# A change to a kernel

A Trainium2 kernel in Tile. Each change is traced through the code before it is run; then its result is given, and at the end why.

## The inputs

From the reference program:

~~~python
D_MODEL = 1024
BATCH = 1
SEQ = 512
DEPTH = 1
DEC_BATCH = 8
DEC_SEQ = 1
PAST_LEN = 4096
PAGE_SIZE = 128
RET_HEADS = 4
RET_DK = 128
RET_DV = 128
GDN_HEADS = 4
GDN_DK = 128
GDN_DV = 128
CONV_W = 4
D_FF = 2816
CHUNK = 64
ROPE_BASE = 10000.0
EPS = 1e-6
RET_QK = RET_HEADS * RET_DK
RET_V = RET_HEADS * RET_DV
GDN_QK = GDN_HEADS * GDN_DK
GDN_V = GDN_HEADS * GDN_DV
CONV_DIM = 2 * GDN_QK + GDN_V
SPLITS = (RET_QK, RET_QK, RET_V, RET_V, CONV_DIM, GDN_V, GDN_HEADS, GDN_HEADS, D_MODEL, D_MODEL)
D_IN = sum(SPLITS)
kernel_name = "hybrid_retention_gdn_macaron_step"
_drawn_inputs = setup_inputs
def setup_inputs(seed: int = 0) -> dict:
    key = jax.random.key(seed)
    ks = iter(jax.random.split(key, 40))
    f32 = jnp.float32
    L = DEPTH
    def nrm(shape, scale):
        return scale * jax.random.normal(next(ks), shape, f32)
    def gain(n):
        return 1.0 + nrm((L, n), 0.02)
    return {
        "x_prompt": nrm((BATCH, SEQ, D_MODEL), 1.0),
        "x_sample": nrm((DEC_BATCH, DEC_SEQ, D_MODEL), 1.0),
        "state_ret": nrm((L, DEC_BATCH, RET_HEADS, RET_DK, RET_DV), 0.1),
        "state_gdn": nrm((L, DEC_BATCH, GDN_HEADS, GDN_DK, GDN_DV), 0.1),
        "state_conv": nrm((L, DEC_BATCH, CONV_W - 1, CONV_DIM), 1.0),
        "ffn1_pre_g": gain(D_MODEL),
        "ffn1_post_g": gain(D_MODEL),
        "ffn1_w_gate": nrm((L, D_MODEL, D_FF), D_MODEL ** -0.5),
        "ffn1_w_up": nrm((L, D_MODEL, D_FF), D_MODEL ** -0.5),
        "ffn1_w_down": nrm((L, D_FF, D_MODEL), D_FF ** -0.5),
        "mix_pre_g": gain(D_MODEL),
        "mix_post_g": gain(D_MODEL),
        "w_in": nrm((L, D_MODEL, D_IN), D_MODEL ** -0.5),
        "ret_norm_g": gain(RET_V),
        "gdn_conv_w": nrm((L, CONV_W, CONV_DIM), CONV_W ** -0.5),
        "gdn_a_log": jnp.log(jax.random.uniform(next(ks), (L, GDN_HEADS), f32, 1.0, 16.0)),
        "gdn_dt_bias": nrm((L, GDN_HEADS), 0.5),
        "gdn_norm_g": gain(GDN_DV),
        "w_ret_branch": nrm((L, RET_V, D_MODEL), RET_V ** -0.5),
        "w_gdn_branch": nrm((L, GDN_V, D_MODEL), GDN_V ** -0.5),
        "w_out": nrm((L, D_MODEL, D_MODEL), D_MODEL ** -0.5),
        "ffn2_pre_g": gain(D_MODEL),
        "ffn2_post_g": gain(D_MODEL),
        "ffn2_w_gate": nrm((L, D_MODEL, D_FF), D_MODEL ** -0.5),
        "ffn2_w_up": nrm((L, D_MODEL, D_FF), D_MODEL ** -0.5),
        "ffn2_w_down": nrm((L, D_FF, D_MODEL), D_FF ** -0.5),
    }
def setup_inputs(seed=0):
    import zlib
    import numpy as np
    out = dict(_drawn_inputs(seed))
    spreads = {}
    factors = {'ffn1_post_g': 3.809,
     'mix_post_g': 10.763,
     'ret_norm_g': 19.582,
     'gdn_norm_g': 25.565,
     'ffn2_pre_g': 17.769,
     'ffn2_post_g': 34.286}
    for name, (base, spread) in spreads.items():
        noise = np.random.default_rng([zlib.crc32(name.encode()), seed]).standard_normal(out[name].shape)
        drawn = base * np.exp(spread * noise) if base else spread * noise
        out[name] = __import__('jax').numpy.asarray(drawn.astype(out[name].dtype))
    for name, factor in factors.items():
        out[name] = (out[name] * factor).astype(out[name].dtype)
    return out
~~~

## The kernel

This version passes the check below. Parts that the changes do not touch are left out, as marked.

~~~python
import numpy as np
import concourse.bass as bass
import concourse.tile as tile
from concourse import mybir
from contextlib import ExitStack
F32 = mybir.dt.float32
F32R = mybir.dt.float32r
AF = mybir.ActivationFunctionType
ALU = mybir.AluOpType
AX = mybir.AxisListType
PSUM = bass.MemoryType.PSUM
DRAM = bass.MemoryType.DRAM
P = 128
D = 1024
KD = D // P
SEQ = 512
DEC = 8
TOK = SEQ + DEC
FF = 2816
KF = FF // P
H = 4
NCH = SEQ // P
CONV_W = 4
# ... lines 24 to 34 stand in the diff
RQ, RK, RV, RG, CQ, CK, CV, GZ, GR, GG, GAB = range(11)
def proj_order():
    order = [(GAB, 0)]
    for group in ((CK, CQ, CV), (RQ, RK, RV), (RG,), (GZ,)):
        order += [(kind, h) for h in range(H) for kind in group]
    for kind in (GR, GG):
        order += [(kind, m) for m in range(KD)]
    return order
def units():
# ... lines 44 to 50 stand in the diff
            n = len(proj_order()) - 2 * KD
            out += [("win", i, 0, 8) for i in range(n)]
            for i in range(n, n + 2 * KD, 2):
# ... lines 54 to 68 stand in the diff
        self.sm = pool("small", bufs=8)
        self.ps = pool("ps", bufs=8, space=PSUM)
# ... lines 71 to 82 stand in the diff
        self.share_split = False
        self.hold = False
        self.now = 0
    def spawn(self, gen):
        self.tasks.append([self.now, gen])
    def tick(self):
        self.now += 1
        self.prefetch()
        for t in list(self.tasks):
            if t[0] <= self.now:
                try:
                    t[0] = self.now + (next(t[1]) or 1)
                except StopIteration:
                    self.tasks.remove(t)
    def finish(self):
        while self.tasks:
            self.tick()
    def name(self, s):
        self.n += 1
# ... lines 102 to 111 stand in the diff
    def const(self, name, shape):
        return self.cpool.tile(list(shape), F32, name=self.name(name))
    def bank(self, name):
# ... lines 115 to 150 stand in the diff
        self.prefetch()
# ... lines 152 to 173 stand in the diff
        count = 0
        steps = [None] * len(jobs)
        for hf in range(2):
            n = HALVES[hf][1]
            ps = [None] * len(jobs)
            order = [(j, s) for j in range(len(jobs)) for s in range(size)]
            if by_k:
                order = [(j, s) for s in range(size) for j in range(len(jobs))]
            for j, s in order:
                if steps[j] is None:
                    steps[j] = [(w, i, k) for w, ks in jobs[j]() for i, k in enumerate(ks)]
                w, i, k = steps[j][s]
                while len(xs[hf]) <= k:
                    self.tick()
# ... lines 188 to 228 stand in the diff
    def square_sum(self, acc, src, hf, first, eng):
        nc = self.nc
        n = HALVES[hf][1]
        if first:
            nc.scalar.activation(acc, src, AF.Square)
        else:
            sq = self.work("s", n)
# ... lines 236 to 248 stand in the diff
            self.square(k, 0, nc.scalar)
            yield 1
        while len(xs[1]) < KD:
            yield 1
        self.prefetch(True, 1)
        cut = 4
        for k in range(KD):
            self.square(k, 1, nc.gpsimd if k < cut else nc.scalar)
        self.prefetch(True, 1)
        for k in range(1, cut):
            for z in (0, cut):
# ... lines 260 to 290 stand in the diff
            ts = []
# ... lines 292 to 330 stand in the diff
                ws.append((self.next_unit(), range(k, k + cnt)))
# ... lines 332 to 337 stand in the diff
        self.staged([job] * held, sum(pieces), xin, "dn", lambda j, hf, ps: evac(KD - held + j, hf, ps), False)
        return xs, r
    def two_first(self, xs, name, by_k):
        banks = [[None, None], [None, None]]
# ... lines 342 to 381 stand in the diff
        warm = c.tile([P, 1], F32, name="warm")
        nc.gpsimd.memset(warm, 0.0)
# ... lines 384 to 391 stand in the diff
        nc.gpsimd.memset(self.mhalf, -0.5)
# ... lines 393 to 412 stand in the diff
            xs[0] += [self.split_x(k + z, 0, V_G1PRE) for z in range(2)]
        self.split(1, [slice(k, k + 2) for k in range(0, KD, 2)])
        xs[1] += [self.split_x(k, 1, V_G1PRE) for k in range(KD)]
# ... lines 416 to 422 stand in the diff
                if k:
                    add_eng.tensor_tensor(acc, acc, self.sq[k][:, c0 : c0 + n], ALU.add)
# ... lines 425 to 440 stand in the diff
        self.kcol = c.tile([P, H], F32, name="kcol")
        nc.sync.dma_start(out=self.kcol, in_=a["ret_col"])
        def positions():
            self.cos = sl("cos", (P, TOK))
            self.sin = sl("sin", (P, TOK))
            nc.sync.dma_start(out=self.cos, in_=a["rope"][:, 0, :])
            nc.sync.dma_start(out=self.sin, in_=a["rope"][:, 1, :])
            self.dT = sl("dT", (P, H, P))
            nc.sync.dma_start(out=self.dT, in_=a["ret_d"])
# ... lines 450 to 456 stand in the diff
        self.eye4 = sl("eye4", (P, 4, 32))
        nc.sync.dma_start(out=self.eye4, in_=a["eye4"])
        nc.sync.dma_start(out=self.cdec[:, :, 0:PAD, :], in_=a["sconv"])
        self.cprm = c.tile([P, 12, PAD], F32, name="cprm")
# ... lines 461 to 466 left out
        self.gcol = None
        self.dec_done = set()
        tiles, gate, lead = {}, {}, {}
# ... lines 470 to 517 left out
        for kind, h in proj_order()[: -2 * KD]:
            project(kind, h)
        yx, part = [[], []], []
        for out, g in ((RG, GR), (GZ, GG)):
            for m in range(0, KD, 2):
                project(g, m)
                project(g, m + 1)
                if m == 0:
                    while any((out, h) not in self.oparts for h in range(H)) or out not in self.dec_done:
                        self.tick()
                    self.finish_decode(out)
                    ox = [[self.ohl[out, h, hf] for h in range(H)] for hf in range(2)]
                hi, lo = self.next_unit()
                for z in range(2):
                    ks = slice(z * H, (z + 1) * H)
# ... lines 533 to 545 stand in the diff
                )
            return
# ... lines 548 to 560 stand in the diff
            nc.vector.scalar_tensor_tensor(
                out=yl[:, cs], in0=t, scalar=0.5, in1=yh[:, cs].bitcast(F32), op0=ALU.mult, op1=ALU.subtract
            )
            yx[hf].append((yh[:, cs], yl[:, cs]))
    def tr(self, out, in_):
        p = in_.shape[0]
# ... lines 567 to 573 stand in the diff
        nc, c = self.nc, self.cpool
        yield 4
        pt = self.bank("gt")
        for i in range(NCH):
            self.tr(pt[:, i * 8 : i * 8 + 8], rows[0:8, i * P : (i + 1) * P])
        self.tr(pt[0:DEC, 32:40], rows[0:8, SEQ:TOK])
# ... lines 580 to 583 left out
        dt = self.vec[:, V_DT : V_DT + H]
        ptv = pt[:, 0:40].rearrange("p (c g) -> p c g", g=8)
        nc.vector.tensor_tensor(ga[:, 0:4, :], ptv[:, 0:4, 0:4], dt.unsqueeze(1).to_broadcast([P, 4, H]), ALU.add)
# ... lines 587 to 593 left out
        nc.scalar.activation(gb, gb, AF.Exp, scale=-1.0)
# ... lines 595 to 624 left out
        self.gcol = c.tile([P, NCH, H], F32, name="gcol")
# ... lines 626 to 633 left out
    def decays(self, h):
        nc = self.nc
        pb = self.bank("gbc")
# ... lines 637 to 643 left out
        for i in range(NCH):
            nc.vector.scalar_tensor_tensor(
                out=dt[:, i, :],
                in0=pb[:, i * P : (i + 1) * P],
                scalar=self.gcol[:, i, h : h + 1],
                in1=self.negm,
                op0=ALU.subtract,
                op1=ALU.add,
# ... lines 652 to 654 left out
        nc.vector.tensor_tensor(e, pb.rearrange("p (c i) -> p c i", i=P)[:, :, P - 1], self.gcol[:, :, h], ALU.subtract)
        nc.scalar.activation(e, e, AF.Exp)
        return eg, dt
    def conv(self, ps, kind, h):
        nc = self.nc
# ... lines 660 to 670 stand in the diff
        nc.scalar.activation(acc, cin[:, 0:SEQ], AF.Copy, scale=w[:, 0:1])
        for j in range(1, CONV_W):
            nc.vector.scalar_tensor_tensor(
                out=acc, in0=cin[:, j : j + SEQ], scalar=w[:, j : j + 1], in1=acc, op0=ALU.mult, op1=ALU.add
            )
        self.spawn(self.silu_later(acc))
        return acc
    def silu_later(self, t):
        yield 5
        self.nc.scalar.activation(t, t, AF.Silu)
# ... lines 681 to 687 stand in the diff
            nc.vector.tensor_tensor(t[0:64], ps[hf][64:128], self.sin[0:64, c0 : c0 + n], ALU.mult)
            nc.vector.tensor_tensor(t[64:128], ps[hf][0:64], self.sin[64:128, c0 : c0 + n], ALU.mult)
            nc.vector.tensor_tensor(o, o, t, ALU.add)
        nc.gpsimd.tensor_copy(self.rdec[:, 0 if kind == RQ else 1, h, :], out[:, SEQ:TOK])
        return out
    def bc(self, col):
        return col.unsqueeze(2).to_broadcast([P, NCH, P])
    def transposed(self, src):
        pt = self.bank("tr")
# ... lines 697 to 704 left out
        nc.scalar.activation(kd, self.transposed(k), AF.Copy, scale=self.kcol[:, h : h + 1])
# ... lines 706 to 751 left out
    def gdn_head(self, h, q, k, v):
# ... lines 753 to 773 left out
        tt = nc.vector.tensor_tensor
# ... lines 775 to 823 left out
        for i in range(NCH):
# ... lines 825 to 832 left out
            pu = self.bank("pu")
# ... lines 834 to 862 left out
    def inverse(self, AT, out, eng):
        nc, a = self.nc, self.a
        sl = self.slot
        NB = P // 32
        s1 = self.dram.tile([NB, NCH, 32, 32], F32, tag="s1", name=self.name("s1"), bufs=2)
# ... lines 868 to 890 left out
        s2 = self.dram.tile([NB, NCH, 32, 32], F32, tag="s2", name=self.name("s2"), bufs=2)
# ... lines 892 to 905 left out
        pair = [(slice(p * 64, p * 64 + 32), slice(p * 64 + 32, p * 64 + 64)) for p in range(2)]
# ... lines 907 to 940 left out
    def finish_head(self, kind, h, sg):
# ... lines 942 to 946 left out
        nc.vector.tensor_copy(sgd, sg[:, SEQ:TOK])
        src = self.ro if kind == RG else self.go
        while src[h] is None:
            yield 1
        yield 6
        g = self.vec[:, V_RNORM + h : V_RNORM + h + 1] if kind == RG else self.vec[:, V_GNORM : V_GNORM + 1]
        pt = self.transposed(src[h].rearrange("p c i -> p (c i)"))
        hi = self.slot("oh", (P, TOK), F32R)
        lo = self.slot("ol", (P, TOK), F32R)
        f = sg[:, 0:SEQ]
        nc.vector.scalar_tensor_tensor(out=f, in0=pt, scalar=g, in1=f, op0=ALU.mult, op1=ALU.mult)
        nc.scalar.copy(hi[:, 0:SEQ], f)
# ... lines 959 to 965 stand in the diff
        self.nc.tensor.matmul(ps[:, 0:n], self.ones, src, start=True, stop=True)
        return ps[:, 0:n]
    def rsqrt(self, src, n, scale, name, out):
        nc = self.nc
        ps = self.bank("cs")
        nc.tensor.matmul(ps[0:n, 0:1], src, self.ones[:, 0:1], start=True, stop=True)
        m = self.small(name, [P, 1])
        nc.vector.tensor_scalar(m[0:n], ps[0:n, 0:1], scale, EPS, ALU.mult, ALU.add)
        r = self.small(name, [P, 1])
        nc.gpsimd.tensor_tensor(r[0:n], m[0:n], self.mhalf[0:n], ALU.pow)
        yield 5
        pb = self.bank("cb")
# ... lines 978 to 989 left out
    def state_update(self, rows, k, src, decay, out):
        nc = self.nc
        for i in range(8):
            h, b0 = i // 2, 4 * (i % 2)
            rb = self.slot("rb", (P, 4, P))
# ... lines 995 to 1011 left out
    def state_products(self, src, rhs, n):
        nc = self.nc
        acc = self.cpool.tile([P, 32 * n], F32, name=self.name("sp"))
# ... lines 1015 to 1024 left out
    def decode_ret(self):
        nc, c = self.nc, self.cpool
        q, k, v = (self.rdec[:, i] for i in range(3))
        ks = c.tile([P, H, DEC], F32, name="rks")
# ... lines 1029 to 1032 left out
        acc = self.prod
# ... lines 1034 to 1042 left out
        sq = self.small("rsq", [P, 32])
# ... lines 1044 to 1054 left out
    def decode_gdn(self):
# ... lines 1056 to 1060 left out
        acc, tmp = both[:, 0], both[:, 1]
        w = self.vec[:, V_CONV : V_CONV + 48].rearrange("p (t j) -> p t j", j=CONV_W)
        tt = nc.vector.tensor_tensor
# ... lines 1064 to 1070 left out
        sq = self.small("gsq", [P, 64])
# ... lines 1072 to 1087 left out
        u = c.tile([P, H, DEC], F32, name="gu")
# ... lines 1089 to 1096 left out
        sq = self.small("gosq", [P, H, DEC])
# ... lines 1098 to 1109 left out
    def finish_decode(self, kind):
        nc = self.nc
        on = self.on_dec_r if kind == RG else self.on_dec_g
        for h in range(H):
            hi, lo, g = self.oparts[kind, h]
# ... lines 1115 to 1133 left out
    for kind, h in proj_order():
# ... lines 1135 to 1209 left out
~~~

## The check

Each version is built for the chip and then run in the instruction-level simulator with its race detector on. The run must end, and the outputs must be finite and agree with the reference within bounds. A version can fail by a data race, a semaphore race, a deadlock, NaN or inf, wrong values, a read of memory that it has not written, or a refusal by the build. The simulator fills memory that was never written with NaN and refuses most reads of bytes that still belong to an earlier tile. Tile gives a tile its slot at its first write; tiles of one tag take their slots in the order in which the code first writes them, while other ready work may be reordered; a deadlock over slots is found when the kernel is built.

## Change 1, to the kernel above

~~~diff
--- before.py
+++ after.py
@@ -24,11 +24,17 @@
 PAST = 4096
 EPS = 1e-6
 DK_SCALE = 128 ** -0.5
-HALVES = ((0, 256, 2, 128), (256, 264, 3, 88))
+HC = TOK // 2
+HALVES = ((0, HC), (HC, HC))
+PIECES, PW = 4, HC // 4
+KH = KD // 2
 PAD = CONV_W - 1
 TURN = 48
 WARM = 9
-RAW_BUFS, SPLIT_BUFS, AHEAD = 2, 5, 2
+RAW_BUFS, SPLIT_BUFS, AHEAD = 2, 9, 2
+SLOTS = 68
+PLAIN = 2
+SPLIT_H = 10
 V_G1PRE, V_G1POST, V_MPRE, V_MPOST, V_G2PRE, V_G2POST = 0, 8, 16, 24, 32, 40
 V_RNORM, V_GNORM, V_CONV, V_ALOG, V_DT = 48, 52, 53, 101, 105
 V_COLS = 109
@@ -44,7 +50,10 @@
     out = []
     for f in (1, 2):
         for m in range(KF):
-            out += [(f"gu{f}", 2 * m, 0, 8), (f"gu{f}", 2 * m + 1, 0, 8)]
+            if m < PLAIN:
+                out += [(f"gu{f}", 2 * m, 0, 8), (f"gu{f}", 2 * m + 1, 0, 8)]
+            else:
+                out += [("seven", f, m, i) for i in range(7)]
         for d in range(KD):
             out += [(f"dn{f}", d, 0, 8), (f"dn{f}", d, 8, 15), (f"dn{f}", d, 15, 22)]
         if f == 1:
@@ -54,15 +63,14 @@
                 out += [("win", i, 0, 8), ("win", i + 1, 0, 8), ("wbr", (i - n) // 2, 0, 8)]
             out += [("wo", m, 0, 8) for m in range(KD)]
     return out
+SEVEN = ((0, "B11"), (1, "B21"), (0, "T2"), (2, "T3"), (0, "T1"), (2, "T4"), (0, "B22"))
 class Kernel:
     def __init__(self, ctx, tc, a):
         self.tc, self.nc, self.a = tc, tc.nc, a
         nc = tc.nc
         pool = lambda name, **kw: ctx.enter_context(tc.tile_pool(name=name, **kw))
         self.cpool = pool("const", bufs=1)
-        self.xpool = pool("resid", bufs=1)
-        self.xs = pool("xs", bufs=32)
-        self.big = pool("big", bufs=44)
+        self.big = pool("big", bufs=SLOTS)
         self.raw = pool("raw", bufs=RAW_BUFS)
         self.whl = pool("whl", bufs=SPLIT_BUFS)
         self.wk = pool("wk", bufs=2)
@@ -71,12 +79,21 @@
         self.dram = pool("scratch", bufs=1, space=DRAM)
         self.n = 0
         self.unit_list = units()
+        self.group, g = [], -1
+        for u in self.unit_list:
+            g += u[0] != "seven" or u[3] == 0
+            self.group.append(g)
+        self.group.append(g + 1)
+        self.first_of = {}
+        for j, g in enumerate(self.group):
+            self.first_of.setdefault(g, j)
         kinds = [u[0] for u in self.unit_list]
-        self.on_pool = {kinds.index(u) + n for u in ("win", "gu2") for n in (3, 4)}
+        self.on_pool = {kinds.index("win") + n for n in (3, 4)} | {kinds.index("gu2") + 3}
         self.urgent = {kinds.index("win") + 2, kinds.index("gu2") + 2}
         self.loaded = {}
         self.split_done = {}
         self.raw_next = self.split_next = self.use_next = 0
+        self.slots_used = 0
         self.freed = []
         self.ahead = 0
         self.tasks = []
@@ -102,10 +119,8 @@
         return f"{s}_{self.n}"
     def slot(self, name, shape=(P, TOK), dt=F32):
         return self.big.tile(list(shape), dt, tag="b", name=self.name(name))
-    def half(self, name, n, dt=F32):
-        return self.xs.tile([P, n], dt, tag="x", name=self.name(name))
     def work(self, tag, n):
-        bufs = {"t": 3, "s": 2, "u": 2}.get(tag, 1)
+        bufs = {"t": 3, "s": 3, "u": 3, "v": 2}.get(tag, 1)
         return self.wk.tile([P, n], F32, tag=tag, name=self.name(tag), bufs=bufs)
     def small(self, name, shape):
         return self.sm.tile(list(shape), F32, tag="s", name=self.name(name))
@@ -115,36 +130,73 @@
         return self.ps.tile([P, 512], F32, tag="p", name=self.name(name))
     def dbank(self, name, n):
         return self.bank(name)[:, 0:n]
-    def load_to(self, i):
-        while self.raw_next < min(i, len(self.unit_list)):
-            kind, m, k0, k1 = self.unit_list[self.raw_next]
-            t = self.raw.tile([P, k1 - k0, P], F32, tag="raw", name=self.name("raw"))
-            if self.raw_next:
-                self.nc.sync.dma_start(out=t, in_=self.a[kind][m, :, k0:k1, :])
+    def load_to(self, j):
+        nc, a = self.nc, self.a
+        while self.raw_next < min(self.group[min(j, len(self.unit_list))] + RAW_BUFS, self.group[-1]):
+            u = self.unit_list[self.first_of[self.raw_next]]
+            if u[0] == "seven":
+                w, m = a[f"gu{u[1]}"], u[2]
+                t = self.raw.tile([P, KD, P], F32, tag="raw", name=self.name("raw"))
+                s1, s3, a22 = (self.slot(x, (P, KH, P)) for x in ("s1", "s3", "a22"))
+                nc.sync.dma_start(out=t, in_=w[2 * m])
+                nc.sync.dma_start(out=s1, in_=w[2 * m + 1, :, 0:KH])
+                nc.sync.dma_start(out=s3, in_=w[2 * m, :, 0:KH])
+                nc.sync.dma_start(out=a22, in_=w[2 * m + 1, :, KH:KD])
+                nc.gpsimd.dma_start(out=s1, in_=w[2 * m + 1, :, KH:KD], accum_op=ALU.add)
+                nc.gpsimd.dma_start(out=s3, in_=w[2 * m + 1, :, 0:KH], accum_op=ALU.add)
+                t = [t[:, 0:KH], t[:, KH:KD], None, s3, s1, a22, None]
+            else:
+                kind, m, k0, k1 = u
+                t = self.raw.tile([P, k1 - k0, P], F32, tag="raw", name=self.name("raw"))
+                nc.sync.dma_start(out=t, in_=a[kind][m, :, k0:k1, :])
             self.loaded[self.raw_next] = t
             self.raw_next += 1
+    def cost(self, j):
+        return 1 if self.unit_list[j][0] == "seven" else 2
     def prefetch(self, force=False, most=9):
         if self.hold and not force:
             return
         free = SPLIT_BUFS + sum(1 for t in self.freed if force or t + 2 <= self.now)
         last = self.split_next + most
-        while self.split_next < min(self.use_next + self.ahead, free, last, len(self.unit_list)):
+        while self.split_next < min(last, len(self.unit_list)):
             j = self.split_next
+            seven = self.cost(j) == 1
+            if j >= self.use_next + (8 if seven and self.ahead else self.ahead) or self.slots_used + self.cost(j) > free:
+                break
+            if seven:
+                self.split_seven(j)
+            else:
+                nk = self.unit_list[j][3] - self.unit_list[j][2]
+                self.split(j, [slice(z, z + 2) for z in range(0, nk, 2)] if j in self.urgent else [slice(0, nk)])
+            self.load_to(self.split_next)
+    def started(self, j):
+        self.split_next += 1
+        self.slots_used += self.cost(j)
+    def split(self, j, parts):
+        if j not in self.split_done:
+            self.load_to(j)
             nk = self.unit_list[j][3] - self.unit_list[j][2]
-            self.split(j, [slice(z, z + 2) for z in range(0, nk, 2)] if j in self.urgent else [slice(0, nk)])
-            self.load_to(self.split_next + RAW_BUFS)
-    def split(self, j, parts):
-        self.load_to(j + 1)
-        if j not in self.split_done:
-            nk = self.unit_list[j][3] - self.unit_list[j][2]
-            self.split_done[j] = tuple(self.whl.tile([P, nk, P], F32R, tag=t, name=self.name("w" + t)) for t in ("hi", "lo"))
-            self.split_next += 1
-        t = self.loaded[j]
+            self.split_done[j] = tuple(self.whl.tile([P, nk, P], F32R, tag="w", name=self.name("w" + t)) for t in ("hi", "lo"))
+            self.started(j)
+        t = self.loaded[self.group[j]]
         hi, lo = self.split_done[j]
         eng = self.nc.gpsimd if j in self.on_pool or self.share_split and j % 2 else self.nc.vector
         for ks in parts:
             self.nc.scalar.copy(hi[:, ks], t[:, ks])
             eng.tensor_tensor(lo[:, ks], t[:, ks], hi[:, ks].bitcast(F32), ALU.subtract)
+    def split_seven(self, j):
+        nc = self.nc
+        self.load_to(j)
+        i = self.unit_list[j][3]
+        t = self.loaded[self.group[j]]
+        if t[i] is None:
+            t[i] = self.slot("s2" if i == 2 else "s4", (P, KH, P))
+            nc.vector.tensor_tensor(t[i], t[4] if i == 2 else t[2], t[0] if i == 2 else t[1], ALU.add)
+        w = self.whl.tile([P, 2, KH, P], F32R, tag="w", name=self.name("w7"))
+        self.split_done[j] = (w[:, 0], w[:, 1])
+        self.started(j)
+        nc.scalar.copy(w[:, 0], t[i])
+        nc.vector.tensor_tensor(w[:, 1], t[i], w[:, 0].bitcast(F32), ALU.subtract)
     def next_unit(self):
         i = self.use_next
         self.use_next += 1
@@ -152,22 +204,26 @@
         if i not in self.split_done:
             self.prefetch(True)
         return self.split_done.pop(i)
-    def passes(self, w, k, xhl, half, ps, first, last):
+    def release(self, n=2):
+        self.freed += [self.now] * n
+    def passes(self, w, k, xhl, ps, first, last, more=False):
         hi, lo = w
         xh, xl = xhl
         mm = self.nc.tensor.matmul
-        mm(ps, hi[:, k, :], xh, start=first, stop=False)
-        mm(ps, hi[:, k, :], xl, start=False, stop=False)
-        mm(ps, lo[:, k, :], xh, start=False, stop=last)
+        mm(ps, hi[:, k, :], xh, start=first, stop=False, skip_group_check=more)
+        mm(ps, hi[:, k, :], xl, start=False, stop=False, skip_group_check=more)
+        mm(ps, lo[:, k, :], xh, start=False, stop=last, skip_group_check=more)
     def product(self, ws, xs, name, release=1):
-        ps = [self.dbank(name, n) for _, n, _, _ in HALVES]
+        ps = [self.dbank(name, n) for _, n in HALVES]
         steps = [(w, i, k) for w, ks in ws for i, k in enumerate(ks)]
         last = len(steps) - 1
         for s, (w, i, k) in enumerate(steps):
             for hf in range(2):
-                self.passes(w, i, xs[hf][k], hf, ps[hf], s == 0, s == last)
+                while len(xs[hf]) <= k:
+                    self.tick()
+                self.passes(w, i, xs[hf][k], ps[hf], s == 0, s == last)
             if s == last or steps[s + 1][0] is not w:
-                self.freed += [self.now] * release
+                self.release(2 * release)
             self.tick()
         return ps
     def staged(self, jobs, size, xs, name, done, by_k):
@@ -188,41 +244,46 @@
                 if ps[j] is None:
                     ps[j] = self.dbank(name, n)
                 last = s == size - 1
-                self.passes(w, i, xs[hf][k], hf, ps[j], s == 0, last)
+                self.passes(w, i, xs[hf][k], ps[j], s == 0, last)
                 if hf and (last or steps[j][s + 1][0] is not w):
-                    self.freed.append(self.now)
+                    self.release()
                 count += 1
                 if count % 2 == 0:
                     self.tick()
                 if last:
                     done(j, hf, ps[j])
-    def root(self, ps, w, n, scale):
+    def root(self, ps, n, scale, plus=None):
         m = self.small("ms", [P, n])
-        self.nc.vector.tensor_scalar(m[0:w], ps[0:w, 0:n], scale, EPS, ALU.mult, ALU.add)
+        if plus is None:
+            self.nc.vector.tensor_scalar(m[0:PW], ps[0:PW, 0:n], scale, EPS, ALU.mult, ALU.add)
+        else:
+            self.nc.vector.scalar_tensor_tensor(out=m[0:PW], in0=ps[0:PW, 0:n], scalar=scale, in1=plus, op0=ALU.mult, op1=ALU.add)
         r = self.small("rs", [P, n])
-        self.nc.gpsimd.tensor_tensor(r[0:w], m[0:w], self.mhalf[0:w].to_broadcast([w, n]), ALU.pow)
-        return r
-    def spread(self, out, col, w):
-        self.nc.tensor.matmul(out, col.to_broadcast([w, P]), self.ident[0:w, 0:w], start=True, stop=True)
-    def rstd(self, acc, hf, scale, wait):
-        nc = self.nc
-        _, n, pieces, w = HALVES[hf]
+        self.nc.gpsimd.tensor_tensor(r[0:PW], m[0:PW], self.mhalf[0:PW].to_broadcast([PW, n]), ALU.pow)
+        return m, r
+    def sums(self, ps, acc, n):
+        for c in range(n):
+            self.nc.tensor.matmul(ps[0:PW, c : c + 1], acc[:, c * PW : (c + 1) * PW], self.ones[:, 0:1], start=True, stop=True)
+    def spread(self, r):
+        pb = self.bank("rb")
+        for c in range(PIECES):
+            self.nc.tensor.matmul(
+                pb[:, c * PW : (c + 1) * PW], r[0:PW, c : c + 1].to_broadcast([PW, P]), self.ident[0:PW, 0:PW], start=True, stop=True
+            )
+        return pb[:, 0:HC]
+    def rstd(self, acc, scale, wait, plus):
         ps = self.bank("ss")
-        for c in range(pieces):
-            nc.tensor.matmul(ps[0:w, c : c + 1], acc[:, c * w : (c + 1) * w], self.ones[:, 0:1], start=True, stop=True)
-        r = self.root(ps, w, pieces, scale)
+        self.sums(ps, acc, PIECES)
+        _, r = self.root(ps, PIECES, scale, plus)
         yield wait
-        pb = self.bank("rb")
-        for c in range(pieces):
-            self.spread(pb[:, c * w : (c + 1) * w], r[0:w, c : c + 1], w)
-        return pb[:, 0:n]
+        return self.spread(r)
     def split_x(self, k, hf, gcol):
         nc = self.nc
-        c0, n, _, _ = HALVES[hf]
+        c0, n = HALVES[hf]
         x = self.x[k][:, c0 : c0 + n]
         g = self.vec[:, gcol + k : gcol + k + 1]
-        hi = self.half("xh", n, F32R)
-        lo = self.half("xl", n, F32R)
+        t = self.slot("xhl", (P, 2, n), F32R)
+        hi, lo = t[:, 0], t[:, 1]
         nc.scalar.activation(hi, x, AF.Copy, scale=g)
         nc.vector.scalar_tensor_tensor(out=lo, in0=x, scalar=g, in1=hi.bitcast(F32), op0=ALU.mult, op1=ALU.subtract)
         return hi, lo
@@ -236,13 +297,13 @@
             nc.scalar.activation(sq, src, AF.Square)
             eng.tensor_tensor(acc, acc, sq, ALU.add)
     def square(self, k, hf, eng):
-        c0, n, _, _ = HALVES[hf]
+        c0, n = HALVES[hf]
         x, out = self.x[k][:, c0 : c0 + n], self.sq[k][:, c0 : c0 + n]
         if eng is self.nc.scalar:
             eng.activation(out, x, AF.Square)
         else:
             eng.tensor_tensor(out, x, x, ALU.mult)
-    def pre_rms(self, xs, r):
+    def pre_rms(self, xs, r, plus):
         nc = self.nc
         self.sq = sq = [self.slot("sq") for _ in range(KD)]
         for k in range(KD):
@@ -260,31 +321,32 @@
                 nc.vector.tensor_tensor(sq[z], sq[z], sq[z + k], ALU.add)
         nc.vector.tensor_tensor(sq[0], sq[0], sq[cut], ALU.add)
         yield 10
-        yield from self.inverse_rms(sq[0], r)
+        yield from self.inverse_rms(sq[0], r, plus)
         self.hold = False
-    def inverse_rms(self, acc, r):
-        nc = self.nc
-        pieces, w = 5, TOK // 5
+    def inverse_rms(self, acc, r, plus):
+        nc = self.nc
         ps = self.bank("ss")
-        for c in range(pieces):
-            nc.tensor.matmul(ps[0:w, c : c + 1], acc[:, c * w : (c + 1) * w], self.ones[:, 0:1], start=True, stop=True)
-        s = self.root(ps, w, pieces, 1.0 / D)
+        self.sums(ps, acc, 2 * PIECES)
+        m, s = self.root(ps, 2 * PIECES, 1.0 / D)
+        if plus is not None:
+            nc.vector.tensor_scalar(plus[0:PW], m[0:PW], EPS, None, ALU.mult)
         yield 2
         out = self.wk.tile([P, TOK], F32, tag="rb", name=self.name("rb"), bufs=1)
-        pb = self.bank("rb")
-        for c in range(4):
-            self.spread(pb[:, c * w : (c + 1) * w], s[0:w, c : c + 1], w)
-        self.spread(ps[:, 8 : 8 + w], s[0:w, 4:5], w)
-        nc.scalar.copy(out[:, 0 : 4 * w], pb[:, 0 : 4 * w])
-        nc.vector.tensor_copy(out[:, 4 * w : TOK], ps[:, 8 : 8 + w])
-        for hf, (c0, n, _, _) in enumerate(HALVES):
+        for hf, (c0, n) in enumerate(HALVES):
+            pb = self.spread(s[:, hf * PIECES : (hf + 1) * PIECES])
+            if hf:
+                nc.vector.tensor_copy(out[:, c0 : c0 + n], pb)
+            else:
+                nc.scalar.copy(out[:, c0 : c0 + n], pb)
+        for hf, (c0, n) in enumerate(HALVES):
             r[hf] = out[:, c0 : c0 + n]
-    def post(self, y, acc, hf, gnext, xs, r):
-        nc = self.nc
-        c0, n, _, _ = HALVES[hf]
+    def post(self, y, acc, hf, gnext, xs, r, plus, plus_next):
+        nc = self.nc
+        c0, n = HALVES[hf]
+        cs = slice(c0, c0 + n)
         self.hold = gnext is not None
         yield 1
-        r2 = yield from self.rstd(acc, hf, 1.0 / D, 2 if gnext is None else 3)
+        r2 = yield from self.rstd(acc, 1.0 / D, 2 if gnext is None else 3, plus and plus[0:PW, hf * PIECES : (hf + 1) * PIECES])
         if gnext is None:
             r2s = self.work("u", n)
             nc.scalar.copy(r2s, r2)
@@ -292,39 +354,40 @@
             for i in range(KD + 1):
                 if i < KD:
                     alone = i in (1, 4)
-                    ts.append(self.half("t", n))
-                    (nc.gpsimd if alone else nc.vector).tensor_tensor(ts[i], y[hf][i], r2s if alone else r2, ALU.mult)
+                    ts.append(self.slot("t", (P, n)))
+                    (nc.gpsimd if alone else nc.vector).tensor_tensor(ts[i], y[i][:, cs], r2s if alone else r2, ALU.mult)
                 if i:
                     k = i - 1
-                    xk = self.x[k][:, c0 : c0 + n]
+                    xk = self.x[k][:, cs]
                     (nc.gpsimd if k in (1, 4, 6) else nc.vector).tensor_tensor(xk, xk, ts[k], ALU.add)
-                    nc.sync.dma_start(out=self.a["yT"][:, k, c0 : c0 + n], in_=xk)
+                    nc.sync.dma_start(out=self.a["yT"][:, k, cs], in_=xk)
                 yield 1
             return
         if hf:
-            self.spawn(self.pre_rms(xs, r))
+            self.spawn(self.pre_rms(xs, r, plus_next))
         lag = 2
         for k in range(KD + lag):
             if k < KD:
                 t = self.work("t", n)
-                nc.vector.tensor_tensor(t, y[hf][k], r2, ALU.mult)
-                xk = self.x[k][:, c0 : c0 + n]
+                nc.vector.tensor_tensor(t, y[k][:, cs], r2, ALU.mult)
+                xk = self.x[k][:, cs]
                 nc.gpsimd.tensor_tensor(xk, xk, t, ALU.add)
             if k >= lag:
                 xs[hf].append(self.split_x(k - lag, hf, gnext))
             yield 1
-    def down(self, xin, pieces, gpost, gnext, store, held):
-        nc = self.nc
-        y = [[], []]
-        acc = [self.work(f"acc{hf}", HALVES[hf][1]) for hf in range(2)]
+    def down(self, xin, pieces, gpost, gnext, held, plus=None, plus_next=None, x_from=None):
+        nc = self.nc
+        y = []
+        acc = [self.work(f"acc{hf}", HC) for hf in range(2)]
         xs, r = [[], []], [None, None]
         def evac(d, hf, ps):
-            t = store(HALVES[hf][1])
+            if len(y) <= d:
+                y.append(self.slot("y"))
+            c0, n = HALVES[hf]
             self.square_sum(acc[hf], ps, hf, d == 0, nc.vector)
-            nc.vector.tensor_scalar(t, ps, gpost[:, d : d + 1], None, ALU.mult)
-            y[hf].append(t)
+            nc.vector.tensor_scalar(y[d][:, c0 : c0 + n], ps, gpost[:, d : d + 1], None, ALU.mult)
             if d == KD - 1:
-                self.spawn(self.post(y, acc[hf], hf, gnext, xs, r))
+                self.spawn(self.post(y, acc[hf], hf, gnext, xs, r, plus, plus_next))
         def job():
             ws, k = [], 0
             for cnt in pieces:
@@ -332,6 +395,10 @@
                 k += cnt
             return ws
         for d in range(KD - held):
+            if d == 2 and x_from is not None:
+                self.x = [self.slot("x") for _ in range(KD)]
+                for k in range(KD):
+                    nc.sync.dma_start(out=self.x[k], in_=x_from[:, k, :])
             ps = self.product(job(), xin, "dn")
             for hf in range(2):
                 evac(d, hf, ps[hf])
@@ -342,40 +409,144 @@
         early = self.slot("early")
         def done(j, hf, ps):
             if j == 0:
-                c0, n, _, _ = HALVES[hf]
+                c0, n = HALVES[hf]
                 self.nc.scalar.copy(early[:, c0 : c0 + n], ps)
                 ps = early[:, c0 : c0 + n]
             banks[j][hf] = ps
         self.staged([lambda: [(self.next_unit(), range(KD))]] * 2, KD, xs, name, done, by_k)
         return banks
-    def ffn(self, xs, r, gpost, gnext, by_k=True):
-        nc = self.nc
+    def token_factors(self, xs, gcol, F):
+        nc = self.nc
+        while len(xs[1]) < KD:
+            yield 1
+        yield 4
+        for k in range(KH):
+            b = [self.slot("xg"), self.slot("xg")]
+            for z in range(2):
+                kk = k + z * KH
+                nc.scalar.activation(b[z], self.x[kk], AF.Copy, scale=self.vec[:, gcol + kk : gcol + kk + 1])
+            b11, b12 = b[0][:, 0:HC], b[0][:, HC:TOK]
+            b21, b22 = b[1][:, 0:HC], b[1][:, HC:TOK]
+            ta, tb = self.slot("ta", (P, 2, HC)), self.slot("tb", (P, 2, HC))
+            tt = nc.vector.tensor_tensor
+            tt(ta[:, 0], b11, b12, ALU.subtract)
+            tt(ta[:, 1], b12, b22, ALU.subtract)
+            tt(tb[:, 0], ta[:, 1], b11, ALU.subtract)
+            tt(tb[:, 1], tb[:, 0], b21, ALU.add)
+            yield 1
+            for t, names in ((ta, ("T1", "T3")), (tb, ("T2", "T4"))):
+                hi, lo = self.slot("th", (P, 2, HC), F32R), self.slot("tl", (P, 2, HC), F32R)
+                nc.scalar.copy(hi, t)
+                tt(lo, t, hi.bitcast(F32), ALU.subtract)
+                for z in range(2):
+                    F[names[z]].append((hi[:, z], lo[:, z]))
+            F["B11"].append(xs[0][k])
+            F["B21"].append(xs[0][k + KH])
+            F["B22"].append(xs[1][k + KH])
+            yield 2
+        F["done"] = True
+    def seven(self, F, name, at):
+        banks = [None] * 3
+        for i, (b, tokens) in enumerate(SEVEN):
+            w = self.next_unit()
+            new = banks[b] is None
+            if new:
+                banks[b] = self.dbank(name, HC)
+            n = len(F[tokens])
+            for k in range(n):
+                self.passes(w, k, F[tokens][k], banks[b], new and k == 0, k == n - 1, not new)
+                if k % 2:
+                    self.tick()
+            self.release(1)
+            at(i, banks)
+    def ffn(self, xs, r, gpre, gpost, gnext, plus, plus_next, x_from):
+        nc = self.nc
+        tt = nc.vector.tensor_tensor
         hx = [[], []]
+        hs = []
+        F = {x: [] for x in ("B11", "B21", "B22", "T1", "T2", "T3", "T4")}
+        def split_h(h):
+            hh = self.slot("hh", (P, TOK), F32R)
+            hl = self.slot("hl", (P, TOK), F32R)
+            nc.scalar.copy(hh, h)
+            yield 1
+            tt(hl, h, hh.bitcast(F32), ALU.subtract)
+            for hf, (c0, n) in enumerate(HALVES):
+                hx[hf].append((hh[:, c0 : c0 + n], hl[:, c0 : c0 + n]))
         def hidden(pg, pu):
             while r[0] is None or r[1] is None:
                 self.tick()
-            hh = self.slot("hh", (P, TOK), F32R)
-            hl = self.slot("hl", (P, TOK), F32R)
-            for hf, (c0, n, _, _) in enumerate(HALVES):
+            h = self.slot("h")
+            for hf, (c0, n) in enumerate(HALVES):
                 t = self.work("t", n)
-                nc.vector.tensor_tensor(t, pg[hf], r[hf], ALU.mult)
+                tt(t, pg[hf], r[hf], ALU.mult)
                 s = self.work("s", n)
                 nc.scalar.activation(s, t, AF.Silu)
-                u = self.work("u", n)
-                nc.vector.tensor_tensor(u, pu[hf], r[hf], ALU.mult)
-                nc.vector.tensor_tensor(u, u, s, ALU.mult)
-                nc.scalar.copy(hh[:, c0 : c0 + n], u)
-                nc.vector.tensor_tensor(hl[:, c0 : c0 + n], u, hh[:, c0 : c0 + n].bitcast(F32), ALU.subtract)
-                hx[hf].append((hh[:, c0 : c0 + n], hl[:, c0 : c0 + n]))
-        held = self.two_first(xs, "g", by_k)
-        for m in range(1, KF):
+                tt(h[:, c0 : c0 + n], pu[hf], s, ALU.mult)
+            self.spawn(split_h(h))
+        def pair(m):
+            h = self.slot("h")
+            v = {}
+            def end(a):
+                t = self.work("t", HC)
+                tt(t, a, r[1], ALU.mult)
+                s = self.work("s", HC)
+                nc.scalar.activation(s, t, AF.Silu)
+                yield 1
+                tt(h[:, HC:TOK], v["c22"], s, ALU.mult)
+                if m < SPLIT_H:
+                    yield 1
+                    yield from split_h(h)
+                else:
+                    hs.append(h)
+            def at(i, banks):
+                a, b, c = banks
+                if i == 0:
+                    v["p1"] = self.work("u", HC)
+                    nc.scalar.copy(v["p1"], a)
+                elif i == 1:
+                    t = v["t"] = self.work("t", HC)
+                    tt(t, v["p1"], b, ALU.add)
+                    tt(t, t, r[0], ALU.mult)
+                elif i == 2:
+                    v["s"] = self.work("s", HC)
+                    v["u"] = self.work("u", HC)
+                    nc.scalar.activation(v["s"], v["t"], AF.Silu)
+                    nc.scalar.copy(v["u"], a)
+                elif i == 3:
+                    v["q"] = self.work("u", HC)
+                    nc.scalar.copy(v["q"], c)
+                elif i == 4:
+                    v["c22"] = self.work("v", HC)
+                    tt(v["c22"], v["q"], a, ALU.subtract)
+                elif i == 5:
+                    t = self.work("t", HC)
+                    tt(t, c, v["u"], ALU.subtract)
+                    tt(h[:, 0:HC], t, v["s"], ALU.mult)
+                else:
+                    self.spawn(end(a))
+            self.seven(F, "sv", at)
+        self.spawn(self.token_factors(xs, gpre, F))
+        held = self.two_first(xs, "g", True)
+        for m in range(1, PLAIN):
             pg = self.product([(self.next_unit(), range(KD))], xs, "g")
             pu = self.product([(self.next_unit(), range(KD))], xs, "u")
             if held:
                 hidden(*held)
                 held = None
             hidden(pg, pu)
-        return self.down(hx, (8, 7, 7), gpost, gnext, lambda n: self.half("y", n), 1)
+        while "done" not in F:
+            self.tick()
+        for m in range(PLAIN, KF):
+            pair(m)
+        def late():
+            while len(hx[1]) < SPLIT_H or len(hs) < KF - SPLIT_H:
+                yield 1
+            for h in hs:
+                yield from split_h(h)
+                yield 1
+        self.spawn(late())
+        return self.down(hx, (8, 7, 7), gpost, gnext, 1, plus, plus_next, x_from)
     def run(self):
         nc, a = self.nc, self.a
         c = self.cpool
@@ -384,8 +555,7 @@
         nc.scalar.activation(warm, warm, AF.Silu)
         self.vec = c.tile([P, V_COLS], F32, name="vec")
         nc.sync.dma_start(out=self.vec, in_=a["vec"])
-        x = self.xpool.tile([P, KD, TOK], F32, name="x")
-        self.x = [x[:, k, :] for k in range(KD)]
+        self.x = [self.slot("x") for _ in range(KD)]
         self.ones = c.tile([P, P], F32, name="ones")
         nc.gpsimd.memset(self.ones, 1.0)
         self.mhalf = c.tile([P, 1], F32, name="mhalf")
@@ -393,20 +563,16 @@
         ps = self.bank("warm")
         for i in range(WARM):
             nc.tensor.matmul(ps[:, 0:P], self.ones, self.ones, start=True, stop=True)
-        self.load_to(1)
-        for k in range(0, KD, 2):
-            ks = slice(k, k + 2)
-            nc.sync.dma_start(out=self.loaded[0][:, ks], in_=a["gu1"][0, :, ks, :])
-            nc.sync.dma_start(out=x[:, ks, 0:256], in_=a["xT"][:, ks, 0:256])
-        self.load_to(2)
-        for k in range(0, KD, 4):
-            nc.sync.dma_start(out=x[:, k : k + 4, 256:TOK], in_=a["xT"][:, k : k + 4, 256:TOK])
+        self.load_first()
+        for k in range(KD):
+            nc.sync.dma_start(out=self.x[k][:, HC:TOK], in_=a["xT"][:, k, HC:TOK])
         self.cst = c.tile([P, 3, P], F32, name="cst")
         nc.sync.dma_start(out=self.cst, in_=a["cst"])
         self.ident, self.triu, self.negm = (self.cst[:, i, :] for i in range(3))
         self.gh = c.tile([P, 16], F32, name="gh")
         nc.vector.tensor_scalar(self.gh[:, 0:8], self.vec[:, V_G1POST : V_G1POST + 8], 0.5, None, ALU.mult)
         nc.vector.tensor_scalar(self.gh[:, 8:16], self.vec[:, V_G2POST : V_G2POST + 8], 0.5, None, ALU.mult)
+        plus1, plus2 = self.const("plus1", [P, 2 * PIECES]), self.const("plus2", [P, 2 * PIECES])
         xs, r = [[], []], [None, None]
         for k in range(0, KD, 2):
             self.split(0, [slice(k, k + 2)])
@@ -416,7 +582,7 @@
         self.split(2, [slice(0, KD)])
         self.sq = [self.slot("sq") for _ in range(KD)]
         for hf, (sq_eng, add_eng) in enumerate(((nc.gpsimd, nc.gpsimd), (nc.scalar, nc.vector))):
-            c0, n, _, _ = HALVES[hf]
+            c0, n = HALVES[hf]
             acc = self.sq[0][:, c0 : c0 + n]
             for k in range(KD):
                 self.square(k, hf, sq_eng)
@@ -425,16 +591,35 @@
         self.ahead = AHEAD
         def begin():
             yield 23
-            yield from self.inverse_rms(self.sq[0], r)
+            yield from self.inverse_rms(self.sq[0], r, plus1)
         self.spawn(begin())
-        xs, r = self.ffn(xs, r, self.gh[:, 0:8], V_MPRE, False)
-        xs, r = self.mixer(xs, r)
-        self.ffn(xs, r, self.gh[:, 8:16], None)
+        xs, r = self.ffn(xs, r, V_G1PRE, self.gh[:, 0:8], V_MPRE, plus1, None, a["xT"])
+        xs, r = self.mixer(xs, r, plus2)
+        x2 = self.dram.tile([P, KD, TOK], F32, name="x2")
+        def keep():
+            while len(xs[1]) < KD:
+                yield 1
+            for k in range(KD):
+                nc.gpsimd.dma_start(out=x2[:, k, :], in_=self.x[k])
+                yield 1
+        self.spawn(keep())
+        self.ffn(xs, r, V_G2PRE, self.gh[:, 8:16], None, plus2, None, x2)
         self.finish()
+    def load_first(self):
+        nc, a = self.nc, self.a
+        t = self.raw.tile([P, KD, P], F32, tag="raw", name=self.name("raw"))
+        self.loaded[0] = t
+        self.raw_next = 1
+        for k in range(0, KD, 2):
+            ks = slice(k, k + 2)
+            nc.sync.dma_start(out=t[:, ks], in_=a["gu1"][0, :, ks, :])
+            for z in (k, k + 1):
+                nc.sync.dma_start(out=self.x[z][:, 0:HC], in_=a["xT"][:, z, 0:HC])
+        self.load_to(0)
     def evac_r(self, out, ps, r, off=0):
-        for hf, (c0, n, _, _) in enumerate(HALVES):
+        for hf, (c0, n) in enumerate(HALVES):
             self.nc.vector.tensor_tensor(out[:, off + c0 : off + c0 + n], ps[hf], r[hf], ALU.mult)
-    def mixer(self, xs, r):
+    def mixer(self, xs, r, plus_next):
         nc, a, c = self.nc, self.a, self.cpool
         sl = self.slot
         self.r = r
@@ -450,7 +635,7 @@
             self.grow = sl("grow", (P, H, P))
             nc.sync.dma_start(out=self.grow, in_=a["ret_row"])
             yield 8
-            for hf, (c0, n, _, _) in enumerate(HALVES):
+            for hf, (c0, n) in enumerate(HALVES):
                 for t in (self.cos, self.sin):
                     nc.gpsimd.tensor_tensor(t[:, c0 : c0 + n], t[:, c0 : c0 + n], r[hf], ALU.mult)
         self.cdec = sl("cdec", (P, 12, CONV_W, DEC))
@@ -533,13 +718,13 @@
                     ps = self.product([((hi[:, ks, :], lo[:, ks, :]), range(H))], ox, "br", z)
                     self.spawn(self.branch(g, m + z, gate.pop((g, m + z)), ps, part, yx))
         self.share_split = False
-        return self.down(yx, (8,), self.vec[:, V_MPOST : V_MPOST + 8], V_G2PRE, lambda n: self.half("m", n), 3)
+        return self.down(yx, (8,), self.vec[:, V_MPOST : V_MPOST + 8], V_G2PRE, 3, None, plus_next)
     def branch(self, g, m, gate, ps, part, yx):
         nc = self.nc
         yield 1
         if g == GR:
             part.append(self.slot("yr", (P, TOK)))
-            for hf, (c0, n, _, _) in enumerate(HALVES):
+            for hf, (c0, n) in enumerate(HALVES):
                 cs = slice(c0, c0 + n)
                 nc.vector.scalar_tensor_tensor(
                     out=part[m][:, cs], in0=gate[:, cs], scalar=1.0, in1=ps[hf], op0=ALU.add, op1=ALU.mult
@@ -548,13 +733,13 @@
         yh = self.slot("yh", (P, TOK), F32R)
         yl = self.slot("yl", (P, TOK), F32R)
         ts = []
-        for hf, (c0, n, _, _) in enumerate(HALVES):
+        for hf, (c0, n) in enumerate(HALVES):
             cs = slice(c0, c0 + n)
             ts.append(self.work("t", n))
             nc.vector.scalar_tensor_tensor(out=ts[hf], in0=gate[:, cs], scalar=1.0, in1=ps[hf], op0=ALU.add, op1=ALU.mult)
             nc.gpsimd.tensor_tensor(ts[hf], ts[hf], part[m][:, cs], ALU.add)
         yield 3
-        for hf, (c0, n, _, _) in enumerate(HALVES):
+        for hf, (c0, n) in enumerate(HALVES):
             cs = slice(c0, c0 + n)
             t = ts[hf]
             nc.scalar.activation(yh[:, cs], t, AF.Copy, scale=0.5)
@@ -567,7 +752,7 @@
         self.nc.tensor.transpose(out, in_, self.ident[0:p, 0:p])
     def gate_rows(self, ps):
         rows = self.slot("rows", (P, TOK))
-        for hf, (c0, n, _, _) in enumerate(HALVES):
+        for hf, (c0, n) in enumerate(HALVES):
             self.nc.vector.tensor_tensor(rows[0:8, c0 : c0 + n], ps[hf][0:8], self.r[hf][0:8], ALU.mult)
         return rows
     def gates(self, rows):
@@ -660,11 +845,11 @@
         i = {CQ: 0, CK: 4, CV: 8}[kind] + h
         cin = self.slot("cin", (P, PAD + SEQ))
         nc.vector.memset(cin[:, 0:PAD], 0.0)
-        for hf in range(2):
-            nc.vector.tensor_tensor(
-                cin[:, PAD + 256 * hf : PAD + 256 * hf + 256], ps[hf][:, 0:256], self.r[hf][:, 0:256], ALU.mult
-            )
-        nc.vector.tensor_tensor(self.cdec[:, i, PAD, :], ps[1][:, 256:264], self.r[1][:, 256:264], ALU.mult)
+        for hf, (c0, n) in enumerate(HALVES):
+            n = min(n, SEQ - c0)
+            nc.vector.tensor_tensor(cin[:, PAD + c0 : PAD + c0 + n], ps[hf][:, 0:n], self.r[hf][:, 0:n], ALU.mult)
+        new = slice(SEQ - HC, HC)
+        nc.vector.tensor_tensor(self.cdec[:, i, PAD, :], ps[1][:, new], self.r[1][:, new], ALU.mult)
         nc.gpsimd.tensor_copy(self.cprm[:, i, :], cin[:, SEQ : SEQ + PAD])
         acc = self.slot("cv", (P, SEQ))
         w = self.vec[:, V_CONV + 4 * i : V_CONV + 4 * i + 4]
@@ -681,7 +866,7 @@
     def rope(self, ps, kind, h):
         nc = self.nc
         out = self.slot("rp", (P, TOK))
-        for hf, (c0, n, _, _) in enumerate(HALVES):
+        for hf, (c0, n) in enumerate(HALVES):
             t = self.work("u", n)
             o = out[:, c0 : c0 + n]
             nc.vector.tensor_tensor(o, ps[hf], self.cos[:, c0 : c0 + n], ALU.mult)
@@ -959,7 +1144,7 @@
         nc.vector.tensor_tensor(lo[:, 0:SEQ], f, hi[:, 0:SEQ].bitcast(F32), ALU.subtract)
         self.sgd[kind, h] = sgd
         self.oparts[kind, h] = (hi, lo, g)
-        for hf, (c0, n, _, _) in enumerate(HALVES):
+        for hf, (c0, n) in enumerate(HALVES):
             self.ohl[kind, h, hf] = (hi[:, c0 : c0 + n], lo[:, c0 : c0 + n])
     def column_sums(self, src, n):
         ps = self.bank("cs")
~~~

### Trace

1. The hunks in order.
- Constants: `HALVES` becomes two spans of 260, with `PIECES, PW = 4, 65`. `SPLIT_BUFS` is 9, `SLOTS` 68.
- `units`: FFN blocks m>=2 become seven units each; `SEVEN` maps a product to a bank (0 to 2) and a token factor.
- Pools: `resid` and `xs` go; `big` grows to 68; `whl` has one tag "w". Tag "s" has 3 bufs, "u" 3, "v" 2.
- `load_to` works by group, with accumulating DMAs into `s1` and `s3`; `prefetch` counts `whl` slots.
- `passes` gains `skip_group_check`; `root`, `sums`, `spread`, `rstd`, `inverse_rms` use 65-token pieces and `plus`.
- `post`/`down`: full-width `y` slots, and x reloaded at d==2.
- `token_factors`, `seven`, `pair`, `late` are new. `run` adds `load_first`, `x2`, `keep`; `conv` is re-split.

2. Space. `big` adds 24*2080 = 49920 bytes. Removed are 32*1056 = 33792, 8*2080 = 16640 and one 4096-byte `whl` buffer, 54528 in all. Four more work tiles of 1040 (1056 if padded to 32) add at most 4224, and `plus1`/`plus2` 64. The net is about -240 bytes or lower, so it fits wherever the passing version did.

3. Is the seven-product algebra right? Name the gate blocks A11, A12 and the up blocks A21, A22. `load_to` gives s1 = A21+A22 and s3 = A11+A21. `split_seven` gives s2 = s1+A11 and s4 = s2+A12. `token_factors` gives T1 = B11-B12, T3 = B12-B22, T2 = B12-B22-B11, T4 = T2+B21.
   - Gate, first half: p1 + bank1 = A11B11+A12B21. Correct.
   - Up, first half, `tt(t, c, v["u"], ALU.subtract)`: s3T3+A22T4-A11B11-s2T2. The B11 coefficient is -A22-A11+s2 = A21; B21 has A22; B12 has s3+A22-s2 = 0; B22 has -s3-A22+s2 = 0. Correct.
   - Up, second half, q - a: s3T3-A11B11-s2T2-s1T1. B11: -A11+s2-s1 = 0; B12: s3-s2+s1 = A21; B22: -s3+s2 = A22. Correct.
   - Gate, second half: A11B11+s2T2+s1T1+s4B22. B11: A11-s2+s1 = 0; B12: s2-s1 = A11; B22: -s2+s4 = A12. Correct.

4. Bank 0 is read after products 0, 2, 4 and 6 and accumulated between reads. Only product 0 has `start`; later ones pass `new and k == 0` = False. The Trainium skill's PSUM page says reads do not alter the written bits and that a synchronised read of a partial sum is allowed. Tile serializes same-bank accesses of two engines. Bank 2 opens with its own start at i=3 and continues at i=5. Every DVE instruction in `at` has at most one PSUM input.

5. Accumulating DMAs: is `s1` complete before the add, and is the engine legal? `nc.sync.dma_start(out=s1,...)` then `nc.gpsimd.dma_start(... accum_op=ALU.add)` write the same tile, so Tile makes the second wait. The DMA page restricts accumulation to GpSimd, which is the issuer. Shapes are [P,4,128] on both sides, fp32.

6. Missing r on the up factor: h is not multiplied by r, so the down output is y/r. Post norm then needs EPS/r². `plus` is `m*EPS` with m = mean+EPS = 1/r², and `root` forms ps/D + plus. Columns 0..3 and 4..7 of eight 65-token sums match hf 0 and 1. `plus1` goes to FFN1; the mixer's `pre_rms` writes `plus2`, read by FFN2's post.

7. Group indices. Units 0..3 are groups 0..3, m=2 is group 4. `load_first` fills group 0 and `load_to(0)` group 1; `split(1)` loads group 2 after all of group 0's splits are traced, so two raw buffers suffice. For sevens, splitting i=6 of group g moves `split_next` to g+1 and loads g+2, after the last read of g's raw tile.

8. `whl` slots. Units 0..2 take 6, unit 3 makes 8, the first seven 9. A `dn` job takes three units, 6 slots, and earlier ones are released before the next job. `slots_used + cost > free` ensures that the matmuls freeing a slot are already traced. `release=z` in `branch` products frees 0 then 2. No unit can be missing at `pop`.

9. Do 68 "b" slots deadlock? In the late pairs: retained xhl are 8 (hf 0) + 4 (B22) = 12; th/tl are 4*4 = 16; hh/hl for m<10 are 20. That makes 48. When group m=21's three tiles are loaded, code stands near m=18, with h10..h17 or h18 (8 to 9), three tiles of m=20 and three of m=21: at most 63, since every read of m=19's tiles is traced. At m=21 it is 48+12+5 = 65. x has left by then, since its last reader is `token_factors`. `late` adds two and frees one h each trip, while the factors' 28 go after the last pair. `down` then has 44+8 y+8 x = 60. `post`'s xhl wait only on hh/hl readers that need no new slot.

10. Earlier peak: x 8, xhl 16, six weight tiles, early 1, about 6 for h0/h1 parts and 16+8 transient factors give about 61. The eight sq slots may overlap but drain without any later slot. The mixer's old 44+8+16 equals 68, so its demand still fits.

11. PSUM banks at `hidden`'s wait for r: held up 2, pg 2, pu 2 = 6. `ss` makes 7 and drains into `root`; each `rb` bank drains into `out`. There is no cycle.

12. Order of hx. `hidden` spawns `split_h` for m=0 then 1; pairs of m<10 finish within a few ticks, against 14 ticks per pair; `late` waits for 10 and 12 entries, then appends in m order. `product` waits at `while len(xs[hf]) <= k`. The list index equals the FF block.

13. x reload. FFN1 reloads from unchanged `xT`. FFN2 reloads from `x2`, which `keep` writes once `len(xs[1])` is 8, long before d==2; Tile orders the DRAM tile. `self.x` is replaced only after `token_factors` and `keep` have traced their reads.

14. `conv`: hf 1 takes 252 prompt columns, 260+252 = 512, and `new` is 252:260, the eight decode tokens. `evac` fills y[d] in order 0..7. Work tags: p1, u, q use three "u" buffers, each read before its reuse is traced. Undisplayed mixer lines that might index halves cannot be judged.

15. Forecast. No fault was found. The riskiest access is slot pressure at the pairs' end, closed by `SPLIT_H = 10`, which keeps later blocks as a single h. The remaining risk is an undisplayed builder check or rounding, where the hi/lo three-pass products leave margin. The version should pass.

Verdict before the run: it passes the check (chance of passing: 76 in 100).

### Result

The version passed the check.

## Why change 1 passed

A near version deadlocked:

~~~text
DeadlockException: Deadlock detected!
Tile raw_1230_7561 (needed by I-7562, InstDMACopy from kernel.py::151) is waiting for a slot of tag 'raw' of pool 'raw' (bufs=2); all of that tag's slots are held by raw_1193_7315, raw_1213_7432.
[cut]
~~~

From that version to this one:

~~~diff
--- before.py
+++ after.py
@@ -33,5 +33,5 @@
 WARM = 9
 RAW_BUFS, SPLIT_BUFS, AHEAD = 2, 9, 2
-SLOTS = 67
+SLOTS = 68
 PLAIN = 2
 SPLIT_H = 10
@@ -121,5 +121,5 @@
         return self.big.tile(list(shape), dt, tag="b", name=self.name(name))
     def work(self, tag, n):
-        bufs = {"t": 4, "s": 3, "u": 3, "v": 2}.get(tag, 1)
+        bufs = {"t": 3, "s": 3, "u": 3, "v": 2}.get(tag, 1)
         return self.wk.tile([P, n], F32, tag=tag, name=self.name(tag), bufs=bufs)
     def small(self, name, shape):
~~~

It holds because the one big pool keeps the old total. The passing kernel had 44 "big" slots, one residual tile the size of 8 slots, and 32 half tiles, worth about 16 slots; 44+8+16 = 68, and the change puts x, `xhl` and y into that pool with `SLOTS = 68`. This rule comes from the code; the message shows what one slot less does.

The near version has `SLOTS = 67` and deadlocks while building. Its other difference, four "t" buffers instead of three, only adds room, so the missing slot is the cause. The message names a `raw` tile: it waits at `nc.sync.dma_start(out=t, in_=a[kind][m, :, k0:k1, :])`, the plain-unit branch, while two earlier raw tiles hold both slots. That is likely the visible end of a chain: an older raw tile is freed only after its split, which stands behind work that needs a "b" slot. The chain itself is cut.

The tile numbers, near 1200, and the plain-unit line place it likely in the mixer rather than in the seven-product pairs; no run shows which "b" tile was short. Dropping a "t" buffer gives back 1056 of the 2080 bytes that the extra slot takes.

On a chip. No chip run of this version is shown, and a pass in the simulator leaves that open.

The trace in hindsight. The forecast was right. Step 10 decided it: "The mixer's old 44+8+16 equals 68", the exact total that one slot less breaks. Step 15 is false in "The riskiest access is slot pressure at the pairs' end": by step 9's own peak of 65 that place fits 67 slots too, and the near version fails with 67, at a plain unit's load, likely in the mixer. Step 2's "about -240 bytes or lower" is loose but not false: its items give 49920+4224+64-54528 = -320, which is lower. The result settles, for the simulator, the unseen mixer lines doubted in step 14 and the builder check doubted in step 15. Step 10's mixer demand rested on left-out lines, carried over by the equal total.

To carry over. When separate tile pools are merged into one, add the old pools in slots of the new size and compare with the new count before counting the new code's peak. Read a deadlock message's named tag as possibly only the end of a chain from another pool.
